# A change to a kernel

A Trainium2 kernel in raw Bass. Each change is traced through the code before it is run; then its result is given, and at the end why.

## The inputs

From the reference program:

~~~python
D_MODEL = 1024
BATCH = 1
SEQ = 256
DEPTH = 2
PLE_DIM = 256
N_EVEN = (DEPTH + 1) // 2
N_ODD = DEPTH // 2
DA_HEADS = 4
DA_HEAD_DIM = 64
DA_V_DIM = 2 * DA_HEAD_DIM
DA_QK_WIDTH = DA_HEADS * 2 * DA_HEAD_DIM
DA_WIDTH = DA_HEADS * DA_V_DIM
ROPE_THETA = 500000.0
ROT_DIM = DA_HEAD_DIM // 4
Q_BLOCK = 128
SC_WIDTH = 512
SC_WIDTH_CONV = 3
EVEN_IN_WIDTH = 3 * DA_QK_WIDTH // 2 * 2 // 2 * 0 + DA_QK_WIDTH * 2 + DA_WIDTH + 3 * SC_WIDTH
GM_WIDTH = D_MODEL
GM_GROUPS = 8
GM_GROUP_CH = GM_WIDTH // GM_GROUPS
GM_CHUNK = 128
D_FF = 2816
N_EXPERTS = 8
TOP_K = 2
MOE_BLOCK = 256
RMS_EPS = 1e-6
LN_EPS = 1e-5
HEAD_DIM = 64
D_MIX = D_MODEL
N_MIXERS = 4
N_GROUP_HEADS = D_MIX // (N_MIXERS * HEAD_DIM)
QB = 128
NEG = -1e30
TINY = 1e-30
BIG = 1e9
SWA_HEADS = N_GROUP_HEADS
SWA_KV_HEADS = 2
SWA_WINDOW = 128
MLA_HEADS = N_GROUP_HEADS
MLA_Q_RANK = 3 * D_MODEL // 16
MLA_KV_RANK = D_MODEL // 8
MLA_NOPE = 64
MLA_ROPE = 32
MLA_V = 64
ROPE_THETA_2 = 10000.0
NSA_CMP_LEN = 32
def setup_inputs(seed=0):
    out = dict(first_inputs(seed))
    for name, value in second_inputs(seed + 1).items():
        if name != "x":
            out[name + "_2"] = value
    return out
def setup_inputs(seed=0):
    import zlib
    import numpy as np
    out = dict(_drawn_inputs(seed))
    spreads = {}
    factors = {'ln_ple': 3.44,
     'c_ln_b': 4.944,
     'norm_mix_g_2': 8.0,
     'norm_mlp_g_2': 4.542,
     'b_ada_2': 2.674,
     'swa_sinks_2': 28.112,
     'mla_q_norm_g_2': 8.0,
     'mla_kv_norm_g_2': 8.0,
     'nsa_cmp_pos_k_2': 8.0,
     'nsa_cmp_pos_v_2': 31.15,
     'nsa_cmp_k_w1_2': 4.334,
     'nsa_cmp_k_w2_2': 4.198,
     'final_norm_g_2': 8.293}
    for name, (base, spread) in spreads.items():
        noise = np.random.default_rng([zlib.crc32(name.encode()), seed]).standard_normal(out[name].shape)
        drawn = base * np.exp(spread * noise) if base else spread * noise
        out[name] = jnp.asarray(drawn.astype(out[name].dtype))
    for name, factor in factors.items():
        out[name] = (out[name] * factor).astype(out[name].dtype)
    return out
~~~

## The kernel

This version passes the check below. Parts that the changes do not touch are left out, as marked.

~~~python
import math
from contextlib import ExitStack
import numpy as np
import concourse.bass as bass
from concourse import mybir
F32 = mybir.dt.float32
F32R = mybir.dt.float32r
I32 = mybir.dt.int32
U32 = mybir.dt.uint32
ALU = mybir.AluOpType
ACT = mybir.ActivationFunctionType
AX = mybir.AxisListType
P = 128
D = 1024
S = 256
KT = D // P
QB = S // P
BANK = 512
SLOT = 2048
HALF = SLOT // 2
RING = 6
PAIRS = 3
MOE_PAIRS = 4
F1 = 2816
NE = 8
J1 = F1 // 256
F2 = 4 * D
J2 = F2 // 256
# ... lines 29 to 43 left out
W_FFN0 = W_OUT0 + 4
W_PLE0 = W_FFN0 + 3 * J1
W_CIN = W_PLE0 + 5
W_COUT = W_CIN + 8
# ... lines 48 to 57 stand in the diff
    held, before = {}, []
    for m, b in enumerate(buffer):
        before.append(held.get(b, -1))
# ... lines 61 to 81 left out
COLS = {}
# ... lines 83 to 98 left out
GROUP_BASE = [0, 4, 16]
# ... lines 100 to 103 left out
def build(nc, a, out):
    stream, consts, pos, lam_in, ln_rows, w_s, sinks, bada_rows, fin_row, x_in = (
        a[n] for n in ("stream", "consts", "pos", "lam", "ln_rows", "w_s", "sinks", "bada_rows", "fin_row", "x"))
    with ExitStack() as ctx:
        def sb(name, shape, dt=F32):
            return ctx.enter_context(nc.sbuf_tensor(name, shape, dt))
        def sem(name):
            return ctx.enter_context(nc.semaphore(name))
        ps = ctx.enter_context(nc.psum_tensor("ps", [P, 8, BANK], F32))
        ring = sb("ring", [P, RING, SLOT])
# ... lines 114 to 122 left out
        ff = sb("ff", [P, 3, BANK])
        arena = sb("arena", [P, 8192])
        grow = sb("grow", [P, 2, D])
        con = sb("con", [P, NCOLS])
        ones = sb("ones", [P, P])
# ... lines 128 to 130 left out
        csilu = sb("csilu", [P, KT])
        ada = sb("ada", [P, 32])
        modg = sb("modg", [P, 2, 8])
# ... lines 134 to 153 left out
        def col(name, a=0, n=None):
            lo, hi = COLS[name]
            return con[:, lo + a:(lo + a + n if n is not None else hi)]
        ident = col("ident")
# ... lines 158 to 164 left out
        ln_g, ln_b = arena[:, 4096:5120], arena[:, 5120:6144]
        ws = arena[:, 6144:7168].rearrange("p (g t) -> p g t", g=8)
# ... lines 167 to 174 left out
        qm = arena[:, 5632:6656].rearrange("p (h s) -> p h s", h=4)
        km = arena[:, 6656:7680].rearrange("p (h s) -> p h s", h=4)
        vm = arena[:, 7680:8192].rearrange("p (b n) -> p b n", b=QB)
# ... lines 178 to 183 stand in the diff
        score = nc.alloc_sbuf_tensor_at("score", [P, 2, 4, S + 1], F32, offset=score_at)
# ... lines 185 to 193 stand in the diff
        def half_buffer(m):
            b = BUFFER[m]
            return (w_hi[:, b, :], w_lo[:, b, :]) if b < PAIRS else (w_hi3[:, :], w_lo3[:, :])
        def bank(b, n=1):
            return ps[:, b:b + n, :].rearrange("p b n -> p (b n)")
        landed = [sem(f"landed{r}") for r in range(RING)]
        hi_ready = sem("hi_ready")
        lo_ready = sem("lo_ready")
# ... lines 202 to 206 left out
        ln_in = sem("ln_in")
        fin_in = sem("fin_in")
        bada_in = sem("bada_in")
# ... lines 210 to 225 left out
        roped = sem("roped")
# ... lines 227 to 235 left out
        mixed_kept = sem("mixed_kept")
        heads_ready = sem("heads_ready")
        catT_ready = sem("catT_ready")
# ... lines 239 to 246 stand in the diff
        ple_gated = sem("ple_gated")
        gelu_done = sem("gelu_done")
# ... lines 249 to 276 left out
        more_landed = [sem(f"more_landed{r}") for r in range(RING)]
        more_hi = sem("more_hi_ready")
# ... lines 279 to 285 stand in the diff
        latroot_ready = sem("latroot_ready")
        latent_ready = sem("latent_ready")
# ... lines 288 to 298 left out
        pool_step = sem("pool_step")
        moe = Pass("moe_", 0, landed, hi_ready, lo_ready, half_done, W_MOE)
# ... lines 301 to 307 stand in the diff
        def bc(ap, n):
            return ap.unsqueeze(2).broadcast_to([ap.shape[0], ap.shape[1], n])
        def rep(ap, n):
            return ap.unsqueeze(1).broadcast_to([ap.shape[0], n, ap.shape[1]])
        block = ctx.enter_context(nc.Block())
# ... lines 313 to 341 stand in the diff
        @block.tensor
        def _(pe):
            def half_slot(m, shape):
                pe.wait_ge(lo_ready, m + 1)
                return [w.rearrange("p (k n) -> p k n", k=shape) for w in half_buffer(m)]
            def product(out_, lhs, rhs, start, stop):
                pe.matmul(out_, lhs[0], rhs[0], start=start, stop=False)
# ... lines 349 to 355 stand in the diff
                        pe.wait_ge(rows_scaled, QB * (k + (k >= 6)) + t + 1)
                    for i in range(4):
# ... lines 358 to 363 stand in the diff
                unsplit[0] = 4 * (k - (k > 4)) + 4
            def x_tile(k):
                if k == KT // 2 and unsplit[0]:
# ... lines 367 to 381 left out
            def row_tile(m, lhs, b0, start, stop, blocks=QB, branch=False):
                w = half_slot(m, 1)
                for t in range(blocks):
                    for h in range(2):
                        last = product(ps[:, b0 + 2 * t + h, :], [v[:, t * P:(t + 1) * P] for v in lhs],
                                       [v[:, 0, h * BANK:(h + 1) * BANK] for v in w], start, stop)
                    if branch and stop and t == 0:
                        last.then_inc(first_rows, 1)
                last.then_inc(half_done, 1)
# ... lines 391 to 506 left out
            def swiglu(n0):
# ... lines 508 to 510 left out
                for j in range(J1 + 1):
                    if j < J1:
                        up(n, [2 * (j % 2), 2 * (j % 2) + 1], j, ready)
                        n += 2
# ... lines 515 to 520 stand in the diff
            tiles(W_QK, 4, 0, True)
# ... lines 522 to 530 left out
            pe.wait_ge(roped, 1)
# ... lines 532 to 542 left out
            def ple(layer, n0):
                row_product(n0, 0)
                pe.wait_ge(ple_split, layer + 1)
                for k in range(2):
# ... lines 547 to 553 stand in the diff
            for t in range(QB):
# ... lines 555 to 653 left out
            def expert(w, turn_, x):
# ... lines 655 to 668 left out
                def turn(j):
                    pe.wait_ge(w.hid_ready, e(J1, j + 1))
# ... lines 671 to 674 left out
                def down(i, j):
                    pe.wait_ge(w.hidT_lo, e(J1, j + 1))
# ... lines 677 to 714 left out
            pe.wait_ge(moe.y_kept, 2 * NE)
# ... lines 716 to 719 left out
            rowsT(5)
# ... lines 721 to 739 stand in the diff
                for k in range(2):
                    last = pe.matmul(ps[:, 6, S:2 * S], ones[:, :], sq[:, (k + 1) * S:(k + 2) * S],
# ... lines 742 to 791 left out
                pe.wait_ge(mixed_kept, GROUP_BASE[1 + l] + 12)
# ... lines 793 to 808 left out
        def _(dve):
            steps = [0]
            def link(ins):
                steps[0] += 1
# ... lines 813 to 824 stand in the diff
                split_to(reach(2 * n))
                dve.wait_ge(half_done, 2 * n)
            def split(hi, lo, src):
# ... lines 828 to 830 left out
            def root(src, n, scale, eps):
                dve.tensor_scalar(stat[:, 0:n], src, scale, eps, ALU.mult, ALU.add).then_inc(root_asked, 1)
# ... lines 833 to 835 left out
            def norm_rows():
# ... lines 837 to 841 left out
                root(stat[:, 8:10], 2, 1.0 / D, RMS_EPS)
                for t in range(QB):
# ... lines 844 to 852 stand in the diff
                    at = slice(None), slice(4 * h, 4 * h + 4), slice(t * P, (t + 1) * P)
                    dve.tensor_tensor(x_lo[at], xT[at], x_hi[at].bitcast(F32), ALU.subtract).then_inc(normed, 1)
                for b in range(4):
                    h, t = b // 2, b % 2
                    dve.wait_ge(rowsT_ready, 4 * k + b + 1)
                    src = ps[:, 4 + b, :].rearrange("p (f s) -> p f s", f=4)
                    dst = xT[:, 4 * h:4 * h + 4, t * P:(t + 1) * P]
                    ins = dve.tensor_tensor(dst, src, bc(gain[:, 4 * h:4 * h + 4], P), ALU.mult)
                    if shift is not None:
# ... lines 862 to 867 stand in the diff
                    lo(3)
            def gain(k):
                return col("gain", 8 * k, 8)
            branches = [0]
            def add_branch(end, gate=None):
# ... lines 873 to 875 left out
                for t in range(QB):
                    if t == 0:
                        dve.wait_ge(first_rows, branches[0])
                    else:
                        dve.wait_ge(half_done, 2 * end)
                    src = bank(4 + 2 * t, 2)
                    if gate is not None:
                        link(dve.tensor_tensor(rows[:, t, :], src, gate, ALU.mult))
                        src = rows[:, t, :]
                    ins = dve.tensor_tensor(resid[:, t, :], resid[:, t, :], src, ALU.add)
                ins.then_inc(resid_ready, 1)
            def attention(layer, meanwhile=None):
                groups = attention_groups(layer)
                base = GROUP_BASE[0 if layer is None else layer + 1]
                def soften(i):
# ... lines 891 to 893 left out
                    src = bank(2 * (g % 2), 2).rearrange("p (u k) -> p u k", u=4)[:, :, 0:kw]
# ... lines 895 to 902 left out
                    else:
                        table = {"swa": col("window", qb * S, kw), "nsac": col("nsac", qb * NCMP, NCMP)}
                        first = {"swa": 0, "moba": 2}.get(kind, 1)
# ... lines 906 to 919 left out
                def finish(i):
# ... lines 921 to 927 left out
                    src = ps[:, 6 + g % 2, 0:4 * w].rearrange("p (u n) -> p u n", u=4)
# ... lines 929 to 962 left out
            def link_kept(ins, g):
                ins.then_inc(mixed_kept, 1)
                dve.wait_ge(mixed_kept, g + 1)
            hids = [0]
            def hidden(j, ready, done, paired):
# ... lines 968 to 977 left out
                split(h_hi[:, p, :], h_lo[:, p, :], ff[:, 2, :]).then_inc(hid_ready, 1)
                hids[0] += 1
            def keep_cat(count, before, gain=None):
                for n in range(count):
                    dve.wait_ge(catT_hi, before + n + 1)
                    t, h = (n, 0) if count == 2 else (n // 2, n % 2)
                    at = slice(None), slice(4 * h, 4 * h + 4), slice(t * P, (t + 1) * P)
                    src = ps[:, 4 + 2 * t + h, :].rearrange("p (f s) -> p f s", f=4)
                    hi = x_hi[at].bitcast(F32)
                    if gain is None:
                        ins = dve.tensor_tensor(x_lo[at], src, hi, ALU.subtract)
                    else:
# ... lines 990 to 999 stand in the diff
            dve.wait_ge(resid_in, 16)
            norm(0, gain(0))
            split_to(PAIRS + 1)
# ... lines 1003 to 1018 left out
            dve.tensor_scalar(turns, turns, -1.0, math.pi / 2, ALU.mult, ALU.add).then_inc(angles_ready, 1)
# ... lines 1020 to 1042 left out
            dve.tensor_tensor(zqk, zqk, rtmp, ALU.add).then_inc(roped, 1)
# ... lines 1044 to 1068 left out
            for t in range(QB):
                ins = dve.tensor_tensor(heads[:, t], heads[:, t], bc(stat[:, 4 * t:4 * t + 4], P), ALU.mult)
                if t == 0:
                    link(ins)
# ... lines 1073 to 1079 stand in the diff
            for j in range(J1):
                hidden(j, lambda j: j + 1, W_FFN0 + swiglu_up(j) + 1, True)
            add_branch(W_FFN0 + 3 * J1)
            dve.wait_ge(resid_ready, 2)
            def ple(layer, n):
                for t in range(QB):
                    for half in range(2):
                        c = slice(half * BANK, (half + 1) * BANK)
                        dve.wait_ge(ple_gated, 4 * layer + 2 * t + half + 1)
                        link(dve.tensor_tensor(rows[:, t, c], rows[:, t, c], ps[:, 4 + 2 * t + half, :], ALU.mult))
                        ins = dve.tensor_tensor(resid[:, t, c], resid[:, t, c], rows[:, t, c], ALU.add)
                        if (t, half) == (1, 1):
                            ins.then_inc(resid_ready, 1)
                            dve.wait_ge(resid_ready, n)
                        else:
                            link(ins)
            def split_ple(layer):
                split(h_hi[:, 0, :], h_lo[:, 0, :], col("ple", 2 * S * layer, 2 * S)).then_inc(ple_split, 1)
            split_ple(0)
# ... lines 1099 to 1105 stand in the diff
                for half in range(2):
                    ins = dve.bn_stats(bn[:, t, half, :], v_rows[:, t, half * BANK:(half + 1) * BANK])
# ... lines 1108 to 1111 left out
            dve.wait_ge(ln_in, 16 * 3)
            for t in range(QB):
# ... lines 1114 to 1116 left out
                dve.tensor_tensor(v_rows[:, t, :], v_rows[:, t, :], ln_b, ALU.add).then_inc(vn_ready, 1)
# ... lines 1118 to 1129 left out
            dve.wait_ge(resid_ready, 4)
# ... lines 1131 to 1220 left out
            def expert(w, turn, x, at):
# ... lines 1222 to 1230 left out
                def lo(j):
                    dve.wait_ge(w.hidT_hi, e(J1, j + 1))
                    c = 256 * (j % 2)
                    dve.tensor_tensor(h_lo[:, j % 2, 0:256], ps[:, 2, c:c + 256], h_hi[:, j % 2, 0:256].bitcast(F32),
                                      ALU.subtract).then_inc(w.hidT_lo, 1)
                for j in range(J1):
# ... lines 1237 to 1240 left out
                    dve.wait_ge(w.act_ready, e(J1, j + 1))
# ... lines 1242 to 1264 left out
            dve.wait_ge(moe.merged, 2 * NE)
# ... lines 1266 to 1269 left out
            dve.memset(most[:, 1:2], 0.0).then_inc(resid_ready, 1)
            dve.wait_ge(resid_ready, 5)
# ... lines 1272 to 1281 left out
                    link(ins)
            ins.then_inc(resid_ready, 1)
# ... lines 1284 to 1312 stand in the diff
                dve.tensor_tensor(flat0[:, 0:3 * S], arena[:, T_CKV * S:(T_CKV + 3) * S],
                                  arena[:, T_CKV * S:(T_CKV + 3) * S], ALU.mult).then_inc(squares_ready, 1)
                split_to(2 * (n0 + B_IN + LATENT_SLOTS) + PAIRS)
# ... lines 1316 to 1328 left out
                split(lat_hi, lat_lo, zT[:, T_CKV:T_CKV + 3, :]).then_inc(latent_ready, 1)
# ... lines 1330 to 1351 left out
                link(dve.tensor_tensor(kpe, kpe, flat0[:, 0:S], ALU.add))
                dve.tensor_copy(km[64:128, :, :], rep(kpe[64:128], 4)).then_inc(mla_ready, 1)
# ... lines 1354 to 1361 stand in the diff
                base = J1 + l * J2
                for j in range(J2):
                    hidden(j, lambda j: base + j + 1, n0 + B_MLP + mlp_up(j) + 1, False)
                add_branch(n0 + B_ALL, grow[:, 1, :])
                dve.wait_ge(resid_ready, 9 + 2 * l)
# ... lines 1367 to 1374 left out
            ins.then_inc(resid_ready, 1)
        @block.scalar
        def _(act):
            steps = [0]
            def link(ins):
                steps[0] += 1
                ins.then_inc(act_step, 1)
                act.wait_ge(act_step, steps[0])
# ... lines 1383 to 1393 stand in the diff
                act.wait_ge(half_done, 2 * n)
            norms = [0]
            def square_rows():
                if norms[0]:
                    act.wait_ge(resid_ready, norms[0])
                act.activation(rows[:, 1, :], resid[:, 1, :], ACT.Square, accum_out=stat[:, 9:10]).then_inc(squared, 1)
                norms[0] += 1
            def norm_hi(k):
                square_rows()
                for b in range(4):
# ... lines 1404 to 1406 left out
                    act.activation(x_hi[at], xT[at], ACT.Copy).then_inc(normed_hi, 1)
            act.dma_start(con[:, 0:FIRST_COLS], consts[:, 0:FIRST_COLS]).then_inc(consts_in, 16)
            act.dma_start(posi[:, :], pos.partition_broadcast(P)).then_inc(params_in, 16)
            act.dma_start(lamv[:, :], lam_in.partition_broadcast(P)).then_inc(params_in, 16)
# ... lines 1411 to 1418 stand in the diff
                for s in range(first, count):
                    slots_done(n0 + s + 1)
                    act.activation(dst[:, 2 * s:2 * s + 2, :].rearrange("p a s -> p (a s)"),
                                   ps[:, s % 4, :], ACT.Copy).then_inc(projT_kept, 1)
            def attention(layer):
# ... lines 1424 to 1437 left out
                def keep(i):
# ... lines 1439 to 1445 left out
                    act.activation(probT[0:kp, g % 2, 0:4 * nkb, :].rearrange("p a b -> p (a b)"),
                                   bank(4, 2)[0:kp, 0:4 * nkb * P], ACT.Copy).then_inc(probT_kept, 1)
# ... lines 1448 to 1453 left out
            def keep_cat(count, before, gain=None):
                for n in range(count):
                    act.wait_ge(catT_ready, before + n + 1)
                    t, half = (n, 0) if count == 2 else (n // 2, n % 2)
                    act.activation(x_hi[:, 4 * half:4 * half + 4, t * P:(t + 1) * P],
                                   ps[:, 4 + 2 * t + half, :].rearrange("p (f s) -> p f s", f=4),
                                   ACT.Copy, scale=1.0 if gain is None else gain).then_inc(catT_hi, 1)
# ... lines 1461 to 1473 left out
            keep_tiles(zbch, 6, W_BCH)
            slots_done(W_V + 2)
# ... lines 1476 to 1497 stand in the diff
                    act.activation(dst[:, b // 2, (b % 2) * BANK:(b % 2 + 1) * BANK], ps[:, 4 * part + b, :], ACT.Gelu)\
                        .then_inc(gelu_done, 1)
# ... lines 1500 to 1505 left out
            def take(w, counts, c0=0):
                for h in range(2):
                    act.wait_ge(w.gathered, counts[h])
                    f = slice(4 * h, 4 * h + 4)
                    act.activation(x_hi[:, f, c0:c0 + P], xT[:, f, 0:P], ACT.Copy).then_inc(w.gathered_hi, 1)
            def moe_hi(s):
                act.wait_ge(moe.hidT_ready, s + 1)
                c = 256 * (s % 2)
                act.activation(h_hi[:, s % 2, 0:256], ps[:, 2, c:c + 256], ACT.Copy).then_inc(moe.hidT_hi, 1)
            def keep_y(e):
                slots_done(down_slot(e * J1 + J1 - 1) + 1)
                for h in range(2):
                    act.activation(y_rows[:, h * BANK:(h + 1) * BANK], ps[:, 4 + h, :], ACT.Copy)                        .then_inc(moe.y_kept, 1)
            def moe_step(s):
# ... lines 1520 to 1528 left out
                if j == 5:
                    act.wait_ge(moe.selT_ready, e + 1)
                    act.activation(selT.rearrange("p b s -> p (b s)"), ps[:, 3, 0:256], ACT.Copy)                        .then_inc(moe.selT_kept, 1)
# ... lines 1532 to 1539 left out
            def expert(w, turn, x, at):
                def e(per, plus):
                    return turn * (2 * per) + (x * per + plus)
                def ahead(halves):
                    for m in range(at[0], min(x * EH + halves + PAIRS, BODY)):
                        n, a = m // 2, m % 2 * HALF
                        act.wait_ge(w.landed[n % RING],
                                    turn * (16 * (BODY // 2 // RING)) + 16 * (w.first // RING + n // RING + 1))
                        if m >= PAIRS:
                            act.wait_ge(w.done, turn * BODY + (2 * w.first + m + 1 - PAIRS))
                        act.activation(w_hi[:, m % PAIRS, :], ring[:, n % RING, a:a + HALF], ACT.Copy)\
                            .then_inc(w.hi_ready, 1)
                        at[0] = m + 1
                def done(halves):
                    ahead(halves)
                    act.wait_ge(w.done, turn * BODY + (2 * w.first + x * EH + halves))
                ahead(0)
                def hi(j):
                    act.wait_ge(w.hidT_ready, e(J1, j + 1))
                    c = 256 * (j % 2)
                    act.activation(h_hi[:, j % 2, 0:256], ps[:, 2, c:c + 256], ACT.Copy).then_inc(w.hidT_hi, 1)
# ... lines 1561 to 1585 left out
            act.dma_start(ln_g, fin_row[0].partition_broadcast(P)).then_inc(fin_in, 16)
# ... lines 1587 to 1589 left out
            ple(1)
# ... lines 1591 to 1604 stand in the diff
                act.wait_ge(gateT_ready, l + 1)
# ... lines 1606 to 1609 left out
                act.activation(v2.rearrange("p b n -> p (b n)"), bank(4, 2), ACT.Copy).then_inc(vrows_kept, 1)
# ... lines 1611 to 1613 left out
                act.activation(vm.rearrange("p b n -> p (b n)"), bank(6), ACT.Copy).then_inc(mlaheads_kept, 1)
# ... lines 1615 to 1619 left out
                act.activation(vcmp[0:NCMP, :], ps[0:NCMP, 7, 64:128], ACT.Copy).then_inc(cmp_kept, 1)
                attention(l)
# ... lines 1622 to 1627 stand in the diff
            act.dma_start(ff[:, 0:2, :].rearrange("p a s -> p (a s)"), fin_row[1].partition_broadcast(P))\
# ... lines 1629 to 1631 left out
        def _(pool):
# ... lines 1633 to 1635 left out
            for n, w in enumerate(widths):
                if n == 5:
# ... lines 1638 to 1643 stand in the diff
    n = w.shape[-1]
# ... lines 1645 to 1648 left out
def row_slots(w):
    return [row_tiles(w[j:j + 256], 2) for j in range(0, w.shape[0], 256)]
# ... lines 1651 to 1662 left out
        both = np.concatenate([w[:, 256 * j:256 * (j + 1)] for w in (w1, w3)], 1)
        out.append([row_tiles(both[0:512], 4), row_tiles(both[512:1024], 4)])
    return out
def lay_out(i):
    f = np.float32
    slots = []
# ... lines 1669 to 1681 left out
    for e in range(NE):
        ups += expert_ups(m1[e], m3[e])
        downs += row_slots(m2[e])
    for s in range(STEPS + 1):
# ... lines 1686 to 1696 stand in the diff
        for name, n in (("swaq", 256), ("swak", 128), ("swav", 128), ("cq", 192), ("ckv", 128), ("kpe", 32),
# ... lines 1698 to 1726 left out
        for j in range(J2 + 1):
            if j < J2:
                slots.append(a[j])
# ... lines 1730 to 1737 stand in the diff
    lm, lf, lp = (np.asarray(i[n]) for n in ("ln_mix", "ln_ffn", "ln_ple"))
# ... lines 1739 to 1772 left out
    con["slot"] = np.tile(np.arange(2 * P, dtype=f), (P, 1))
# ... lines 1774 to 1822 left out
~~~

## The check

Each version is built for the chip and then run in the instruction-level simulator with its race detector on. The run must end, and the outputs must be finite and agree with the reference within bounds. A version can fail by a data race, a semaphore race, a deadlock, NaN or inf, wrong values, a read of memory that it has not written, or a refusal by the build. The simulator fills memory that was never written with NaN and refuses most reads of bytes that still belong to an earlier tile.

## Change 1, to the kernel above

~~~diff
--- before.py
+++ after.py
@@ -48,10 +48,38 @@
 W_MOE = W_COUT + 4
 W_PLE1 = W_MOE + 3 * J1 * NE
 W_BLK = W_PLE1 + 5
-B_ADA, B_IN, B_V, B_SMALL, B_CMP, B_OUT, B_MLP = 0, 24, 33, 35, 36, 38, 42
+B_IN, B_V, B_SMALL, B_CMP, B_OUT, B_MLP = 0, 9, 11, 12, 14, 18
 B_ALL = B_MLP + 2 * J2
 SLOTS = W_BLK + 2 * B_ALL
 LATENT_SLOTS = 6
+ADA_SLOTS = 24
+COLUMN_BANK = ((3, 3), (2, 3))
+def stream_order():
+    order = []
+    hosts = {W_FFN0: (0, 3 * J1), W_BLK + B_MLP: (1, 2 * J2)}
+    host, put = None, 0
+    for n in range(SLOTS):
+        if n in hosts:
+            host, first, put = hosts[n], n, 0
+        if host is not None:
+            l, count = host
+            due = ADA_SLOTS * max(0, n - first - 2) // (count - 3)
+            order += [("ada", ADA_SLOTS * l + a) for a in range(put, due)]
+            put = due
+            if n == first + count - 1:
+                assert put == ADA_SLOTS
+                host = None
+        order.append(("work", n))
+    return order
+ORDER = stream_order()
+PLACE = {what: q for q, what in enumerate(ORDER)}
+def ada_before(n):
+    q = PLACE["work", n]
+    out = []
+    while q and ORDER[q - 1][0] == "ada":
+        q -= 1
+        out.insert(0, ORDER[q][1])
+    return out
 def buffers_of_halves():
     moe = range(2 * W_MOE, 2 * W_PLE1)
     buffer = [(m - moe.start) % MOE_PAIRS if m in moe else m % PAIRS for m in range(2 * SLOTS)]
@@ -178,6 +206,8 @@
         blk_hi, blk_lo = (v[:, :, :].rearrange("p q n -> p (q n)")[:, 0:512]
                           .rearrange("p (v l n) -> p v l n", v=2, n=16) for v in (h_hi, h_lo))
         acth = ff[:, 0:2]
+        acc = arena[:, 2048:8192].rearrange("p (a n) -> p a n", a=6)
+        acc_gates = arena[:, 6144:8192]
         top_at = (nc.sbuf_usable_end - 2 * 4 * KT * P) // 64 * 64
         score_at = (top_at - 4 * 2 * 4 * (S + 1)) // 64 * 64
         assert nc.sbuf_base <= score_at, (nc.sbuf_base, score_at)
@@ -185,9 +215,8 @@
         w_hi3 = nc.alloc_sbuf_tensor_at("w_hi3", [P, HALF], F32R, offset=score_at)
         w_lo3 = nc.alloc_sbuf_tensor_at("w_lo3", [P, HALF], F32R, offset=score_at + 4 * HALF)
         probT = nc.alloc_sbuf_tensor_at("probT", [P, 2, 8, P], F32, offset=top_at)
-        c_hi = nc.alloc_sbuf_tensor_at("c_hi", [P, KT, P], F32R, offset=top_at)
-        c_lo = nc.alloc_sbuf_tensor_at("c_lo", [P, KT, P], F32R, offset=top_at + 4 * KT * P)
-        lat_hi, lat_lo = (v[:, 0:6, :].rearrange("p (v a) n -> p v (a n)", a=2) for v in (c_hi, c_lo))
+        lat_hi = nc.alloc_sbuf_tensor_at("lat_hi", [P, 3, S], F32R, offset=top_at)[:, :, :]
+        lat_lo = nc.alloc_sbuf_tensor_at("lat_lo", [P, 3, S], F32R, offset=top_at + 4 * KT * P)[:, :, :]
         flat0 = score[:, 0].rearrange("p a b -> p (a b)")
         flat1 = score[:, 1].rearrange("p a b -> p (a b)")
         blk = flat1[:, 0:512].rearrange("p (v l n) -> p v l n", v=2, n=16)
@@ -239,8 +268,12 @@
         catT_hi = sem("catT_hi")
         catT_kept = sem("catT_kept")
         ple_split = sem("ple_split")
-        c_split = sem("c_split")
+        bias_clear = sem("bias_clear")
+        folded = sem("folded")
+        ada_summed = sem("ada_summed")
         ada_taken = sem("ada_taken")
+        gates_summed = sem("gates_summed")
+        gates_kept = sem("gates_kept")
         resid_ready = sem("resid_ready")
         act_ready = sem("act_ready")
         hid_ready = sem("hid_ready")
@@ -279,7 +312,6 @@
         more_lo = sem("more_lo_ready")
         more_done = sem("more_done")
         csilu_ready = sem("csilu_ready")
-        grow_ready = sem("grow_ready")
         squares_ready = sem("squares_ready")
         latsum_ready = sem("latsum_ready")
         latms_ready = sem("latms_ready")
@@ -301,7 +333,7 @@
         second_pass = Pass("more_", 1, more_landed, more_hi, more_lo, more_done, 0)
         EH = 2 * 3 * J1
         BODY = 2 * EH
-        assert BODY // 2 % RING == 0 and BODY % PAIRS == 0 and W_MOE % RING == 0
+        assert BODY // 2 % RING == 0 and BODY % PAIRS == 0
         def overflowing(eng):
             eng.wait_ge(routed, 1)
             return eng.value_load(most_i[0:1, 0:1], min_val=0, max_val=S) > P
@@ -313,29 +345,22 @@
         @block.sync
         def _(sp):
             sp.dma_start(resid[:, :, :], x_in.rearrange("(b p) n -> p b n", p=P)).then_inc(resid_in, 16)
-            for r in range(RING):
-                sp.dma_start(ring[:, r, :], stream[r]).then_inc(landed[r], 16)
-            laps = SLOTS // RING
-            moe1 = (W_MOE + 3 * J1 * NE) // RING
-            def laps_of(start, end):
-                with sp.Fori(start, end) as lap:
-                    for r in range(RING):
-                        sp.wait_ge(lo_ready, lap * (2 * RING) + 2 * (r + 1 - RING))
-                        sp.dma_start(ring[:, r, :],
-                                     stream[bass.ds(lap * RING + r, 1)].rearrange("a p n -> (a p) n"))\
-                            .then_inc(landed[r], 16)
-            laps_of(1, moe1)
+            def refill(start, end):
+                for q in range(start, end):
+                    if q >= RING:
+                        kind, n = ORDER[q - RING]
+                        sp.wait_ge({"work": lo_ready, "ada": folded}[kind], 2 * (n + 1))
+                    sp.dma_start(ring[:, q % RING, :], stream[q]).then_inc(landed[q % RING], 16)
+            after_moe = PLACE["work", W_PLE1]
+            refill(0, after_moe)
             with sp.If(overflowing(sp)):
-                sp.wait_ge(lo_ready, 2 * moe1 * RING)
+                sp.wait_ge(lo_ready, 2 * W_PLE1)
                 for i, n in enumerate(slots_by_expert()):
                     if i >= RING:
                         sp.wait_ge(more_lo, 2 * (i + 1 - RING))
-                    sp.dma_start(ring[:, i % RING, :], stream[n]).then_inc(more_landed[i % RING], 16)
+                    sp.dma_start(ring[:, i % RING, :], stream[PLACE["work", n]]).then_inc(more_landed[i % RING], 16)
                 sp.wait_ge(more_lo, 2 * len(slots_by_expert()))
-            laps_of(moe1, laps)
-            for n in range(laps * RING, SLOTS):
-                sp.wait_ge(lo_ready, 2 * (n + 1 - RING))
-                sp.dma_start(ring[:, n % RING, :], stream[n]).then_inc(landed[n % RING], 16)
+            refill(after_moe, len(ORDER))
             sp.wait_ge(resid_ready, 12)
             sp.dma_start(out.rearrange("(b p) n -> p b n", p=P), rows[:, :, :]).then_inc(out_done, 16)
             sp.wait_ge(out_done, 16)
@@ -349,7 +374,7 @@
                 pe.matmul(out_, lhs[0], rhs[1], start=False, stop=False)
                 return pe.matmul(out_, lhs[1], rhs[0], start=False, stop=stop)
             unsplit = [0]
-            def rowsT(k):
+            def rowsT(k, between=None):
                 for n in range(4):
                     h, t = n // 2, n % 2
                     if n < 2:
@@ -358,6 +383,8 @@
                         f = slice((4 * h + i) * P, (4 * h + i + 1) * P)
                         last = pe.transpose(ps[:, 4 + n, i * P:(i + 1) * P], rows[:, t, f], ident)
                     last.then_inc(rowsT_ready, 1)
+                if between is not None:
+                    between()
                 if k == 4:
                     return
                 pe.wait_ge(normed, 4 * (k - (k > 4)) + 2)
@@ -515,6 +542,17 @@
                     if j >= 1:
                         down(n, j - 1, ready, j == 1, j == J1)
                         n += 1
+            def ada_columns(l, p0):
+                for part in (p0, p0 + 1):
+                    for f in range(KT):
+                        c = KT * part + f
+                        last = pe.matmul(ps[:, COLUMN_BANK[l][p0 // 2], c:c + 1], acc[:, part, f * P:(f + 1) * P], ones[:, 0:1],
+                                         start=True, stop=True)
+                last.then_inc(ada_summed, 1)
+            def ada_gates(banks):
+                for n in range(4):
+                    pe.matmul(ps[:, banks[n], :], ones[:, :], acc[:, 4 + n // 2, n % 2 * BANK:(n % 2 + 1) * BANK],
+                              start=True, stop=True).then_inc(gates_summed, 1)
             pe.wait_ge(consts_in, 16)
             pe.wait_ge(consts_made, 1)
             rowsT(0)
@@ -547,7 +585,14 @@
                     row_tile(2 * (n0 + 4) + k, [v[:, 0, k * S:(k + 1) * S] for v in (h_hi, h_lo)], 4, k == 0, k == 1)
             rowsT(2)
             ple(0, W_PLE0)
-            rowsT(3)
+            pe.wait_ge(folded, 2 * ADA_SLOTS)
+            pe.wait_ge(ple_gated, 4)
+            ada_gates((3, 0, 1, 2))
+            pe.wait_ge(gates_kept, 1)
+            ada_columns(0, 0)
+            rowsT(3, lambda: ada_columns(0, 2))
+            pe.wait_ge(ada_taken, 2)
+            pe.wait_ge(gates_kept, 4)
             row_product(W_CIN, 0)
             row_product(W_CIN + 4, 4)
             pe.wait_ge(ws_masked, 1)
@@ -721,19 +766,18 @@
             ple(1, W_PLE1)
             for l in range(2):
                 n0 = W_BLK + l * B_ALL
-                pe.wait_ge(c_split, l + 1)
-                pe.wait_ge(resid_ready, 6 + 3 * l)
-                for part in range(6):
-                    if part == 2:
-                        pe.wait_ge(resid_ready, 7 + 2 * l)
-                    if part >= 4:
-                        pe.wait_ge(ada_taken, 8 * l + 2 * (part - 3))
-                    for k in range(KT):
-                        row_tile(2 * (n0 + B_ADA) + KT * part + k, (c_hi[:, k, :], c_lo[:, k, :]),
-                                 2 * (part % 4), k == 0, k == KT - 1, blocks=1)
-                rowsT(6 + 2 * l)
+                if l == 0:
+                    rowsT(6)
+                else:
+                    pe.wait_ge(folded, 4 * ADA_SLOTS)
+                    ada_columns(1, 0)
+                    rowsT(8, lambda: ada_columns(1, 2))
+                    pe.wait_ge(ada_taken, 4)
                 job0 = 10 + 9 * l
                 tiles(n0 + B_IN, LATENT_SLOTS, job0, True)
+                if l == 1:
+                    ada_gates((4, 5, 6, 7))
+                    pe.wait_ge(gates_kept, 8)
                 pe.wait_ge(squares_ready, l + 1)
                 sq = flat0
                 pe.matmul(ps[:, 6, 0:S], ones[:, :], sq[:, 0:S], start=True, stop=True)
@@ -813,12 +857,34 @@
                 ins.then_inc(dve_step, 1)
                 dve.wait_ge(dve_step, steps[0])
             split_at, split_end = [0], [2 * W_PLE1]
+            def fold(slot):
+                l, q = slot // ADA_SLOTS, PLACE["ada", slot]
+                dve.wait_ge(landed[q % RING], 16 * (q // RING + 1))
+                for h in range(2):
+                    i = 2 * (slot % ADA_SLOTS) + h
+                    k, part = i // 6, i % 6
+                    src = ring[:, q % RING, h * HALF:(h + 1) * HALF]
+                    c = csilu[:, k:k + 1]
+                    if k == 0 and part < 4:
+                        ins = dve.tensor_scalar(acc[:, part, :], src, c, None, ALU.mult)
+                    else:
+                        if k == 0:
+                            dve.wait_ge(bada_in, 16 * (l + 1))
+                        else:
+                            dve.wait_ge(folded, 2 * ADA_SLOTS * l + i - 5)
+                        ins = dve.scalar_tensor_tensor(out=acc[:, part, :], in0=src, scalar=c, in1=acc[:, part, :],
+                                                       op0=ALU.mult, op1=ALU.add)
+                    ins.then_inc(folded, 1)
             def split_to(m_end):
                 for m in range(split_at[0], min(m_end, split_end[0])):
+                    if m % 2 == 0:
+                        for slot in ada_before(m // 2):
+                            fold(slot)
                     dve.wait_ge(hi_ready, m + 1)
                     a = m % 2 * HALF
                     hi, lo = half_buffer(m)
-                    dve.tensor_tensor(lo, ring[:, m // 2 % RING, a:a + HALF], hi.bitcast(F32), ALU.subtract)\
+                    q = PLACE["work", m // 2]
+                    dve.tensor_tensor(lo, ring[:, q % RING, a:a + HALF], hi.bitcast(F32), ALU.subtract)\
                         .then_inc(lo_ready, 1)
                     split_at[0] = m + 1
             def slots_done(n):
@@ -844,9 +910,11 @@
                     dve.tensor_scalar(rows[:, t, :], resid[:, t, :], stat[:, t:t + 1], None, ALU.mult)\
                         .then_inc(rows_scaled, 1)
             ahead = [0]
-            def norm(k, gain, shift=None, splits=True):
+            def norm(k, gain, shift=None, splits=True, before=None, between=None):
                 norm_rows()
                 split_to(ahead[0])
+                if before is not None:
+                    before()
                 def lo(b):
                     h, t = b // 2, b % 2
                     dve.wait_ge(normed_hi, 4 * (k - (k > 4)) + b + 1)
@@ -862,6 +930,8 @@
                         link(ins)
                         ins = dve.tensor_tensor(dst, dst, bc(shift[:, 4 * h:4 * h + 4], P), ALU.add)
                     ins.then_inc(gained, 1)
+                    if b == 3 and between is not None:
+                        between()
                     if b >= 1 and splits:
                         lo(b - 1)
                 if splits:
@@ -990,10 +1060,15 @@
                         ins = dve.scalar_tensor_tensor(out=x_lo[at], in0=src, scalar=gain, in1=hi,
                                                        op0=ALU.mult, op1=ALU.subtract)
                     ins.then_inc(catT_kept, 1)
-            def split_c():
-                link(dve.tensor_copy(c_hi[:, :, :], bc(csilu[:, :], P)))
-                dve.tensor_tensor(c_lo[:, :, :], bc(csilu[:, :], P), c_hi[:, :, :].bitcast(F32), ALU.subtract)\
-                    .then_inc(c_split, 1)
+            def take_columns(l, i):
+                dve.wait_ge(ada_summed, 2 if l == 0 else 3 + i)
+                c = slice(16 * i, 16 * i + 16)
+                dve.tensor_tensor(ada[:, c], ps[:, COLUMN_BANK[l][i], c], col("bada", 32 * l + 16 * i, 16), ALU.add)\
+                    .then_inc(ada_taken, 1)
+            def scale_columns(l, i):
+                dve.wait_ge(ada_taken, 2 * l + i + 1)
+                link(dve.scalar_tensor_tensor(out=modg[:, i, :], in0=ada[:, 16 * i + 8:16 * i + 16], scalar=1.0,
+                                              in1=gain(6 + 2 * l + i), op0=ALU.add, op1=ALU.mult))
             dve.memset(ones[:, :], 1.0).then_inc(consts_made, 1)
             dve.wait_ge(consts_in, 16)
             split_to(PAIRS)
@@ -1073,7 +1148,6 @@
             ins.then_inc(heads_ready, 1)
             keep_cat(2, 0, sub8[:, 0:1])
             dve.wait_ge(csilu_ready, 1)
-            split_c()
             add_branch(W_OUT0 + 4)
             dve.wait_ge(resid_ready, 1)
             norm(1, gain(1))
@@ -1099,7 +1173,12 @@
             norm(2, gain(2))
             slots_done(W_PLE0 + 5)
             ple(0, 3)
-            norm(3, gain(3))
+            def both_columns():
+                take_columns(0, 0)
+                take_columns(0, 1)
+            norm(3, gain(3), between=both_columns)
+            for i in range(2):
+                scale_columns(0, i)
             slots_done(W_COUT)
             for t in range(QB):
                 dve.wait_ge(gelu_done, 4 + 2 * t + 2)
@@ -1284,29 +1363,14 @@
             dve.wait_ge(resid_ready, 7)
             for l in range(2):
                 n0 = W_BLK + l * B_ALL
-                for part in range(4):
-                    slots_done(n0 + B_ADA + 4 * (part + 1))
-                    for h in range(2):
-                        if (l, part, h) != (0, 0, 0):
-                            dve.wait_ge(ada_taken, 8 * l + 2 * part + h)
-                        link(dve.tensor_tensor(ff[:, 2, :].rearrange("p (f s) -> p f s", f=4),
-                                               ps[:, 2 * part + h, :].rearrange("p (f s) -> p f s", f=4),
-                                               rep(ident, 4), ALU.mult))
-                        c = 8 * part + 4 * h
-                        dve.tensor_reduce(ada[:, c:c + 4], ff[:, 2, :].rearrange("p (f s) -> p f s", f=4), AX.X,
-                                          ALU.add).then_inc(ada_taken, 1)
-                dve.wait_ge(ada_taken, 8 * (l + 1))
-                link(dve.tensor_tensor(ada[:, :], ada[:, :], col("bada", 32 * l, 32), ALU.add))
-                for i in range(2):
-                    ins = dve.scalar_tensor_tensor(out=modg[:, i, :], in0=ada[:, 16 * i + 8:16 * i + 16], scalar=1.0,
-                                                   in1=gain(6 + 2 * l + i), op0=ALU.add, op1=ALU.mult)
-                link(ins)
-                slots_done(n0 + B_IN)
-                dve.wait_ge(bada_in, 16 * (l + 1))
-                ins = dve.tensor_tensor(grow[:, :, :].rearrange("p a n -> p (a n)"),
-                                        grow[:, :, :].rearrange("p a n -> p (a n)"), bank(0, 4), ALU.add)
-                ins.then_inc(grow_ready, 1)
-                norm(6 + 2 * l, modg[:, 0, :], ada[:, 0:8])
+                if l == 0:
+                    norm(6, modg[:, 0, :], ada[:, 0:8])
+                else:
+                    def first_columns():
+                        take_columns(1, 0)
+                        scale_columns(1, 0)
+                    norm(8, modg[:, 0, :], ada[:, 0:8], before=first_columns, between=lambda: take_columns(1, 1))
+                    scale_columns(1, 1)
                 job0 = 10 + 9 * l
                 split_to(2 * (n0 + B_IN + 3) + PAIRS)
                 dve.wait_ge(projT_kept, job0 + 3)
@@ -1354,8 +1418,7 @@
                 split_to(2 * (n0 + B_OUT) + PAIRS)
                 attention(l)
                 keep_cat(4, 6 + 4 * l)
-                if l == 0:
-                    split_c()
+                dve.wait_ge(gates_kept, 4 * (l + 1))
                 add_branch(n0 + B_OUT + 4, grow[:, 0, :])
                 dve.wait_ge(resid_ready, 8 + 2 * l)
                 norm(7 + 2 * l, modg[:, 1, :], ada[:, 16:24])
@@ -1383,11 +1446,11 @@
             split_at, split_end = [0], [2 * W_PLE1]
             def split_to(m_end):
                 for m in range(split_at[0], min(m_end, split_end[0])):
-                    n, a = m // 2, m % 2 * HALF
-                    act.wait_ge(landed[n % RING], 16 * (n // RING + 1))
+                    q, a = PLACE["work", m // 2], m % 2 * HALF
+                    act.wait_ge(landed[q % RING], 16 * (q // RING + 1))
                     if BEFORE[m] >= 0:
                         act.wait_ge(half_done, BEFORE[m] + 1)
-                    act.activation(half_buffer(m)[0], ring[:, n % RING, a:a + HALF], ACT.Copy).then_inc(hi_ready, 1)
+                    act.activation(half_buffer(m)[0], ring[:, q % RING, a:a + HALF], ACT.Copy).then_inc(hi_ready, 1)
                     split_at[0] = m + 1
             def slots_done(n):
                 split_to(reach(2 * n))
@@ -1411,8 +1474,6 @@
             for l in range(2):
                 act.dma_start(sink[:, l, :], sinks[l].partition_broadcast(P)).then_inc(params_in, 16)
             act.dma_start(con[:, FIRST_COLS:NCOLS], consts[:, FIRST_COLS:NCOLS]).then_inc(tables_in, 16)
-            act.dma_start(grow[:, :, :].rearrange("p a n -> p (a n)"), bada_rows[0].partition_broadcast(P))\
-                .then_inc(bada_in, 16)
             act.wait_ge(consts_in, 16)
             act.activation(csilu[:, :], col("c"), ACT.Silu).then_inc(csilu_ready, 1)
             def keep_tiles(dst, count, n0, first=0):
@@ -1476,22 +1537,31 @@
             act.activation(v1.rearrange("p b n -> p (b n)"), bank(4, 2), ACT.Copy).then_inc(vrows_kept, 1)
             attention(None)
             keep_cat(2, 0, sub8[:, 0:1])
+            act.wait_ge(bias_clear, 1)
+            act.dma_start(acc_gates[0:1, :], bada_rows[0:1, :]).then_inc(bada_in, 16)
             split_to(2 * (W_OUT0 + 4) + PAIRS)
             norm_hi(1)
             for j in range(J1):
                 activations(j, W_FFN0 + swiglu_up(j) + 1, ACT.Silu, True)
-            slots_done(W_PLE0)
-            act.dma_start(ln_g, ln_rows[0].partition_broadcast(P)).then_inc(ln_in, 16)
-            act.dma_start(ln_b, ln_rows[1].partition_broadcast(P)).then_inc(ln_in, 16)
-            act.dma_start(ws, w_s).then_inc(ln_in, 16)
             def ple(layer):
                 slots_done((W_PLE0, W_PLE1)[layer] + 5)
                 for b in range(4):
                     act.activation(rows[:, b // 2, (b % 2) * BANK:(b % 2 + 1) * BANK], ps[:, b, :], ACT.Sigmoid)\
                         .then_inc(ple_gated, 1)
+            def keep_gates(l, banks):
+                for n in range(4):
+                    act.wait_ge(gates_summed, 4 * l + n + 1)
+                    act.activation(grow[:, n // 2, n % 2 * BANK:(n % 2 + 1) * BANK], ps[:, banks[n], :], ACT.Copy)\
+                        .then_inc(gates_kept, 1)
+            slots_done(W_PLE0)
             norm_hi(2)
             ple(0)
+            keep_gates(0, (3, 0, 1, 2))
             norm_hi(3)
+            act.wait_ge(ada_summed, 2)
+            act.dma_start(ln_g, ln_rows[0].partition_broadcast(P)).then_inc(ln_in, 16)
+            act.dma_start(ln_b, ln_rows[1].partition_broadcast(P)).then_inc(ln_in, 16)
+            act.dma_start(ws, w_s).then_inc(ln_in, 16)
             for part, dst in enumerate((u_rows, v_rows)):
                 slots_done(W_CIN + 4 * part + 4)
                 for b in range(4):
@@ -1591,14 +1661,11 @@
             square_rows()
             for l in range(2):
                 n0 = W_BLK + l * B_ALL
-                if l == 1:
-                    split_to(2 * n0 + PAIRS)
-                    act.wait_ge(resid_ready, 9)
-                    act.dma_start(grow[:, :, :].rearrange("p a n -> p (a n)"), bada_rows[1].partition_broadcast(P))\
-                        .then_inc(bada_in, 16)
                 split_to(2 * (n0 + B_IN) + PAIRS)
                 norm_hi(6 + 2 * l)
                 keep_tiles(zT, LATENT_SLOTS, n0 + B_IN)
+                if l == 1:
+                    keep_gates(1, (4, 5, 6, 7))
                 split_to(2 * (n0 + B_IN + LATENT_SLOTS) + PAIRS + 1)
                 act.wait_ge(latms_ready, l + 1)
                 act.activation(flat0[:, 0:2 * S], flat0[:, 0:2 * S], ACT.Sqrt).then_inc(latroot_ready, 1)
@@ -1622,6 +1689,9 @@
                 keep_cat(4, 6 + 4 * l)
                 split_to(2 * (n0 + B_MLP) + PAIRS)
                 norm_hi(7 + 2 * l)
+                if l == 0:
+                    act.wait_ge(bias_clear, 2)
+                    act.dma_start(acc_gates[0:1, :], bada_rows[1:2, :]).then_inc(bada_in, 16)
                 for j in range(J2):
                     activations(j, n0 + B_MLP + mlp_up(j) + 1, ACT.Relu, False)
             slots_done(SLOTS)
@@ -1638,6 +1708,12 @@
                     pool.wait_ge(ln_in, 16 * 3)
                     pool.affine_select(out=ws, in_=ws, pattern=[[0, 8], [1, P]], compare_op=ALU.is_ge, fill=0.0,
                                        base=0, channel_multiplier=-1).then_inc(ws_masked, 1)
+                if n == 2:
+                    pool.wait_ge(roped, 1)
+                    pool.memset(acc_gates, 0.0).then_inc(bias_clear, 1)
+                if n == 11:
+                    pool.wait_ge(mixed_kept, GROUP_BASE[1] + 12)
+                    pool.memset(acc_gates, 0.0).then_inc(bias_clear, 1)
                 pool.wait_ge(root_asked, n + 1)
                 pool.tensor_tensor(stat[:, 0:w], stat[:, 0:w], neghalf[:, 0:w], ALU.pow).then_inc(root_ready, 1)
 def row_tiles(w, k):
@@ -1686,11 +1762,11 @@
         slots += ups[s] if s < STEPS else []
         slots += [downs[s - 1]] if s >= 1 else []
     slots += row_slots(pg[1]) + row_slots(pp[1])
+    ada = []
     for l in range(2):
         w = np.asarray(i["w_ada_2"])[l]
-        sh1, sc1, g1, sh2, sc2, g2 = (w[:, n * D:(n + 1) * D] for n in range(6))
-        for part in (sh1, sc1, sh2, sc2, g1, g2):
-            slots += row_slots(part)
+        halves = [w[P * k:P * (k + 1), D * n:D * (n + 1)] for k in range(KT) for n in (0, 1, 3, 4, 2, 5)]
+        ada += [np.concatenate(halves[n:n + 2], 1) for n in range(0, len(halves), 2)]
         w = np.asarray(i["w_in_2"])[l]
         z = {}
         at = 0
@@ -1730,8 +1806,8 @@
             if j >= 1:
                 slots.append(b[j - 1])
     assert len(slots) == SLOTS, (len(slots), SLOTS)
-    stream = np.stack(slots)
-    del slots
+    stream = np.stack([{"work": slots, "ada": ada}[kind][n] for kind, n in ORDER])
+    del slots, ada
     def colvec(v):
         return np.asarray(v).reshape(-1, P).T
     con = {}
~~~

### Trace

1. Hunks in order.
 - Constants: `B_IN` becomes 0; `ADA_SLOTS`, `COLUMN_BANK`, `ORDER`, `PLACE`, `ada_before` are new.
 - Buffers: `acc` is arena 2048:8192 in six parts of 1024, `acc_gates` is parts 4 and 5. `lat_hi` and `lat_lo` are allocated directly; `c_hi` and `c_lo` go.
 - Semaphores: `c_split` and `grow_ready` go; `bias_clear`, `folded`, `ada_summed`, `gates_summed`, `gates_kept` come.
 - SP: one `refill` over `ORDER`.
 - PE: `rowsT(between)`, `ada_columns`, `ada_gates`; the row_tile loop over w_ada goes.
 - DVE: `fold`, `norm` hooks, `take_columns`, `scale_columns`.
 - ACT: bias DMAs into one row, `keep_gates`, moved `ln_in` DMAs.
 - Pool: two memsets. Host: w_ada cut into 24 slots a layer.

2. Stream order. Host 0 has 3*J1 = 33 slots, so `due = 24 * max(0, n-first-2) // 30`. Offset 3 gives 0, offset 4 gives 1, offset 17 gives 12, offset 32 gives 24. Host 1 has 32 slots: offset 3 gives 0, offset 4 gives 48//29 = 1, offset 31 gives 24. Both reach the assert with 24. All folds of a layer precede its host's last work slot.

3. Ring reuse. For q >= 6, SP waits on the item at q-6: `lo_ready` 2(n+1) for work, `folded` 2(n+1) for ada. The lo subtraction follows `hi_ready`, so both readers have finished. Ada slot 0 gives `folded` 2, slot 23 gives 48, slot 47 gives 96; each fold increments once per half. Readers wait `16 * (q // RING + 1)`, matching one DMA per lap. Could two DMAs on one landed semaphore overlap? The next is issued only after the consumer of the former, so no.

4. MoE overflow branch. It loads `stream[PLACE["work", n]]` and uses its own semaphores. SP has waited `lo_ready` 2*W_PLE1 first. `refill` resumes at PLACE of W_PLE1, shifted by 24, a multiple of 6. The shown `expert` landed arithmetic uses `w.first`, which is 0 for `second_pass`. The first pass goes through `slots_done` in the lines shown. Its call sites are left out.

5. Values. Host halves run over k, then n in (0,1,3,4,2,5), and `fold` has k = i//6, part = i%6. Slot 0 is i = 0,1; slot 2 is i = 4,5, the gates at k = 0; slot 23 is i = 46,47, k = 7, parts 4,5. The scalar is `csilu[:, k]`. Products sum over k in place and over partitions by ones. The wait for i = 6 is `folded` 1, the increment of i = 0; for i = 47 it is 42, that of i = 41. For layer 1, 48 is added. `csilu_ready` is waited before `add_branch`.

6. Gate bias. Row 0 gets the bias and rows 1 to 127 are zero, so the ones matmul adds it once. Pool memset precedes `bias_clear`, ACT waits on it, and fold waits `bada_in` 16 or 32. The first memset waits `roped` at n == 2, after root 1's `pow` has been issued. Which other attention buffers lie at 6144:8192 is in left-out lines.

7. Does the pool's `n == 11` deadlock? The visible `n == 5` ln_in wait fits norm0, heads, norm1, norm2, norm3, layer norm as roots 0 to 5. Then norm4 is 6 and norm5 is 7. `rows_scaled` uses `k + (k >= 6)`, so an extra norm lies between: it is 8, norm6 is 9, norm7 is 10, norm8 is 11. Pool thus reaches n == 11 after norm7's root, with `mixed_kept` 4 + 12 = 16 already met by layer 0's attention. ACT waits `bias_clear` 2 after `norm_hi(7)`. No cycle. Readers of qm, km and vm are past, since norm7 follows the output branch.

8. Layer 0 PSUM. PE waits `folded` 48 and `ple_gated` 4, which frees banks 0-3 of the sigmoid reads. Gates go to 3,0,1,2; ACT copies in that order. `ada_columns(0,0)` into bank 3 waits `gates_kept` 1. The second columns also use bank 3, but `take_columns(0, i)` waits `ada_summed` 2 for both, so DVE never reads during PE's writes. `row_product(W_CIN)` waits `ada_taken` 2 and `gates_kept` 4. Each column has its own `start=True`; the Trainium skill (PSUM page) says this clears bits, not data, so earlier columns survive.

9. Could `between` deadlock? On PE it comes after the four groups of four transposes and before the `normed` wait. On DVE it comes after gain b = 3, having needed only `rowsT_ready`. `ada_summed` 2 then arrives without a DVE action, and `lo(2)`, `lo(3)` follow. Closed.

10. Arena after layer 0. ACT waits `ada_summed` 2 before loading `ln_g`, `ln_b` (parts 2,3) and `ws` (part 4). Gate matmuls precede the columns on PE; the Trainium skill (TensorE page) has matmuls completing in program order. `keep_gates` has also waited `gates_summed` 4.

11. Layer 1. PE waits `folded` 96, writes columns 0-15 to bank 2; the last down products had needed every `hid_ready`, and DVE's last reads of bank 2, in layer 0's attention, come before those. DVE `before` waits `ada_summed` 3 and takes bank 2; PE writes bank 3 after its transposes, and DVE waits 4. Different banks. `tiles` waits `ada_taken` 4. Modg is scaled after `ada_taken` 3 and 4, linked before norm 8 and norm 9 use it.

12. Layer 1 gates. Tiles keep 12 times 256 columns of zT; gates read 6144:8192. If zT starts at the arena's start, as the `T_CKV * S` reads suggest, these are disjoint. Banks 4-7 were consumed before `normed`. Later qm, km, vm writes follow `squares_ready` products, behind `gates_kept` 8 on PE. ACT's grow overwrite follows `norm_hi(8)`, which waited for the residual that read `grow[:, 1]`. DVE waits `gates_kept` 4 or 8 before `grow[:, 0]`.

13. Space and operands. `lat_hi` takes 3*256*4 = 3072 bytes in a 4096-byte step; its shape [P, 3, S] equals the old view. The new matmuls are F32 by F32; GpSimd memsets SBUF only. Removed PE waits on `resid_ready` 6 and 7 are covered by `rows_scaled` in `rowsT(6)` and by `normed`.

14. Weighing. No fault follows from the printed lines. The riskiest new access is the accumulation in arena 2048:8192 and its reuse, closed by `folded`, `act.wait_ge(ada_summed, 2)` and the pool waits; what remains open is the hidden arena layout at the first memset. The forecast is a pass.

Verdict before the run: it passes the check (chance of passing: 73 in 100).

### Result

The version passed the check. It also gave the right result on a Trainium2 chip.

## Why change 1 passed

A near version failed with a data race:

~~~text
PsumBankConflict: PSUM bank conflict (core 0): DVE READ(ps) and the earlier PE WRITE(ps) both use PSUM bank 3, partitions 0-31, and nothing orders them: the earlier instruction is PE instruction #2238 and engine DVE is only synchronized with PE instructions through #2228.
Prior Instruction I-3977 :  PE Matmult out=[dt.float32@ps_set+1561:[[4096, 128], [1, 1]]] in=[dt.float32@ones_set:[[128, 128], [1, 1]], dt.float32@arena_set+5248:[[8192, 128], [1, 128]]] start_tensor_calc=True stop_tensor_calc=True tile_size=(128, 128) tile_position=(0, 0) 
[cut]
~~~

From that version to this one:

~~~diff
--- before.py
+++ after.py
@@ -54,4 +54,5 @@
 LATENT_SLOTS = 6
 ADA_SLOTS = 24
+COLUMN_BANK = ((3, 3), (2, 3))
 def stream_order():
     order = []
@@ -546,5 +547,5 @@
                     for f in range(KT):
                         c = KT * part + f
-                        last = pe.matmul(ps[:, (3, 2)[l], c:c + 1], acc[:, part, f * P:(f + 1) * P], ones[:, 0:1],
+                        last = pe.matmul(ps[:, COLUMN_BANK[l][p0 // 2], c:c + 1], acc[:, part, f * P:(f + 1) * P], ones[:, 0:1],
                                          start=True, stop=True)
                 last.then_inc(ada_summed, 1)
@@ -1061,7 +1062,7 @@
                     ins.then_inc(catT_kept, 1)
             def take_columns(l, i):
-                dve.wait_ge(ada_summed, 2 * l + i + 1)
+                dve.wait_ge(ada_summed, 2 if l == 0 else 3 + i)
                 c = slice(16 * i, 16 * i + 16)
-                dve.tensor_tensor(ada[:, c], ps[:, (3, 2)[l], c], col("bada", 32 * l + 16 * i, 16), ALU.add)\
+                dve.tensor_tensor(ada[:, c], ps[:, COLUMN_BANK[l][i], c], col("bada", 32 * l + 16 * i, 16), ALU.add)\
                     .then_inc(ada_taken, 1)
             def scale_columns(l, i):
~~~

Layer 0 computes its shift and scale columns as 32 one-column matmuls, all in bank 3 under `COLUMN_BANK = ((3, 3), (2, 3))`. DVE reads that bank in two halves. The first half could easily be read while PE still writes the second. `dve.wait_ge(ada_summed, 2 if l == 0 else 3 + i)` makes both layer 0 reads wait until both calls of `ada_columns` have finished.

The near version waited `2 * l + i + 1`, which is 1 for the first read. Its message names PE #2238 writing `ps_set+1561` from `arena_set+5248`. 1561 is 3 * 512 + 25, so bank 3, column 25. 5248 is 2048 + 3 * 1024 + 128, so part 3, f = 1: the tenth matmul of the second call. DVE was synchronized only through #2228, which fits the last transpose of `rowsT(3, ...)`, placed just before that call. The columns differ, but the bank is shared.

The Trainium skill (PSUM page) states the rule: two engines may not use one bank and quadrant at once, disjoint columns included. The message applies it.

Layer 1 had the same shape in bank 2. The early read is kept there by writing the second half to bank 3, and each half waits for its own sum, 3 and 4. No run shows the near version's layer 1.

The trace in hindsight. The forecast was right. Step 8 decided it: both layer 0 reads wait `ada_summed` 2, so DVE never reads bank 3 during PE's writes. Step 11 did the same for layer 1 with two banks.

Step 9 is false where it says gain b = 3 came after "having needed only `rowsT_ready`": by then `lo(0)` and `lo(1)` have also waited on `normed_hi`. Its conclusion stands, because PE runs the second `ada_columns` before its `normed` wait.

The arena doubt at the first memset, the root count in step 7 and the zT placement in step 12 rested on left-out lines; the pass shows that none of them led to a fault in the simulator, but does not itself prove the count or the placement. The chip run gave the right result.

To carry over. When a PSUM result is split into parts that another engine reads separately, check each read against every later write to the same bank and quadrant, not only to the same columns; wait for all writers, make the later write wait for the read, or give the parts different banks.
